# A change to a kernel

A Trainium2 kernel in Tile. Each change is traced through the code before it is run; then its result is given, and at the end why.

## The inputs

From the reference program:

~~~python
D_MODEL = 1024
BATCH = 1
SEQ = 512
DEPTH = 2
DEC_BATCH = 1
DEC_SEQ = 64
PAST_LEN = 256
CHUNK = 64
N_META = 16
D_RNN = D_MODEL
N_RNN_BLOCKS = 8
RNN_BLOCK = D_RNN // N_RNN_BLOCKS
CONV_W = 4
LRU_C = 8.0
N_HEADS = 8
HEAD_DIM = D_MODEL // (2 * N_HEADS)
V_DIM = 2 * HEAD_DIM
QK_W = N_HEADS * 2 * HEAD_DIM
D_ATT = N_HEADS * V_DIM
IN_COLS = 2 * D_RNN + 2 * QK_W + 2 * D_ATT + 2 * D_MODEL
Q_BLOCK = 128
ROPE_THETA = 10000.0
EPS = 1e-6
kernel_name = "hawk_diffattn_gated_stream_step"
F32 = jnp.float32
_drawn_inputs = setup_inputs
def setup_inputs(seed: int = 0) -> dict:
    key = jax.random.key(seed)
    ks = jax.random.split(key, 32)
    def nrm(k, shape, scale):
        return jax.random.normal(k, shape, F32) * scale
    u = jax.random.uniform(ks[12], (DEPTH, D_RNN), F32, 0.9, 0.999)
    return {
        "x_prompt": nrm(ks[0], (BATCH, SEQ, D_MODEL), 1.0),
        "x_sample": nrm(ks[1], (DEC_BATCH, DEC_SEQ, D_MODEL), 1.0),
        "cache_k": nrm(ks[2], (DEPTH, DEC_BATCH, PAST_LEN, N_HEADS, 2, HEAD_DIM), 1.0),
        "cache_v": nrm(ks[3], (DEPTH, DEC_BATCH, PAST_LEN, N_HEADS, V_DIM), 1.0),
        "state_conv": nrm(ks[4], (DEPTH, DEC_BATCH, CONV_W - 1, D_RNN), 1.0),
        "state_rnn": nrm(ks[5], (DEPTH, DEC_BATCH, D_RNN), 0.5),
        "meta_tokens": nrm(ks[6], (N_META, D_MODEL), 1.0),
        "norm_w": 1.0 + nrm(ks[7], (DEPTH, D_MODEL), 0.01),
        "w_in": nrm(ks[8], (DEPTH, D_MODEL, IN_COLS), D_MODEL ** -0.5),
        "conv_w": nrm(ks[9], (DEPTH, CONV_W, D_RNN), CONV_W ** -0.5),
        "conv_b": nrm(ks[10], (DEPTH, D_RNN), 0.01),
        "w_rg": nrm(ks[11], (DEPTH, N_RNN_BLOCKS, RNN_BLOCK, RNN_BLOCK), RNN_BLOCK ** -0.5),
        "b_rg": nrm(ks[13], (DEPTH, D_RNN), 0.01),
        "w_ig": nrm(ks[14], (DEPTH, N_RNN_BLOCKS, RNN_BLOCK, RNN_BLOCK), RNN_BLOCK ** -0.5),
        "b_ig": nrm(ks[15], (DEPTH, D_RNN), 0.01),
        "lru_lambda": jnp.log(u) - jnp.log1p(-u),
        "lambda_q1": nrm(ks[16], (DEPTH, HEAD_DIM), 0.1),
        "lambda_k1": nrm(ks[17], (DEPTH, HEAD_DIM), 0.1),
        "lambda_q2": nrm(ks[18], (DEPTH, HEAD_DIM), 0.1),
        "lambda_k2": nrm(ks[19], (DEPTH, HEAD_DIM), 0.1),
        "subln_w": 1.0 + nrm(ks[20], (DEPTH, V_DIM), 0.01),
        "w_proj_rnn": nrm(ks[21], (DEPTH, D_RNN, D_MODEL), D_RNN ** -0.5),
        "w_proj_att": nrm(ks[22], (DEPTH, D_ATT, D_MODEL), D_ATT ** -0.5),
        "w_out": nrm(ks[23], (DEPTH, D_MODEL, D_MODEL), D_MODEL ** -0.5),
        "final_norm_w": 1.0 + nrm(ks[24], (D_MODEL,), 0.01),
    }
def setup_inputs(seed=0):
    import zlib
    import numpy as np
    out = dict(_drawn_inputs(seed))
    spreads = {}
    factors = {'norm_w': 4.846,
     'b_rg': 8.0,
     'b_ig': 8.0,
     'lambda_q2': 2.682,
     'lambda_k2': 8.0,
     'subln_w': 8.0,
     'final_norm_w': 32.409,
     'cache_k': 8.0,
     'cache_v': 8.0,
     'conv_b': 4.622}
    for name, (base, spread) in spreads.items():
        noise = np.random.default_rng([zlib.crc32(name.encode()), seed]).standard_normal(out[name].shape)
        drawn = base * np.exp(spread * noise) if base else spread * noise
        out[name] = __import__('jax').numpy.asarray(drawn.astype(out[name].dtype))
    for name, factor in factors.items():
        out[name] = (out[name] * factor).astype(out[name].dtype)
    return out
~~~

## The kernel

This version passes the check below.

~~~python
import math
from contextlib import ExitStack
import numpy as np
import concourse.bass as bass
import concourse.tile as tile
from concourse import mybir
from concourse._compat import with_exitstack
import concourse._compat as _compat
def _warn_once_fixed(msg, *args, **kwargs):
    kwargs.pop("level", None)
    pass
_compat.warn_once_per_call_stack = _warn_once_fixed
_compat.log.warn_once_per_call_stack = _warn_once_fixed
try:
    import concourse.bass as _b
    _b.log.warn_once_per_call_stack = _warn_once_fixed
except Exception:
    pass
FT = mybir.dt.float32
FR = mybir.dt.float32r
BF = mybir.dt.bfloat16
I32 = mybir.dt.int32
AF = mybir.ActivationFunctionType
OP = mybir.AluOpType
AX = mybir.AxisListType
D = 1024
DEPTH = 2
NS, NM, NF = 64, 16, 512
T = NS + NM + NF
PAST = 256
NH = 8
KT = 8
EPS = 1e-6
XR, ZR, QO, KO, VO, ZA, GR, GA = [i * 1024 for i in range(8)]
TW = 596
ARENA = 46
POOL_LO = {("Z", 0), ("Z", 1), ("A", 0)}
MASKED = -3.0e38
def f32(ap):
    return ap.bitcast(FT)
def type_segments(l, c0, n):
    bounds = ((0, 64, "S"), (64, 80, "M"), (80, T, "F")) if l == 0 else ((0, 16, "M"), (16, 80, "S"), (80, T, "F"))
    out = []
    for a, b, t in bounds:
        lo, hi = max(a, c0), min(b, c0 + n)
        if lo < hi:
            out.append((lo, hi - lo, t, lo - a))
    return out
CANON = {"S": 0, "M": 64, "F": 80}
def canon_segments(l, c0, n):
    if l == 0:
        return [(c0, n, c0)]
    return [(a, m, CANON[t] + i) for a, m, t, i in type_segments(l, c0, n)]
def order_rnn():
    return ("ga0 ga1 ga2 ga3 ga4 ga5 ga6 ga7 xr0 zr0 xr1 zr1 xr2 zr2 xr3 zr3 xr4 zr4 pa0 pa1 xr5 zr5 pa2 "
            "xr6 zr6 pa3 xr7 zr7 pa4 pa5 pa6 pa7").split()
def block_order(l):
    out = [f"{x}{h}" for h in range(NH) for x in "ABVZ"] + order_rnn()
    for nm in ("gr", "pr") + (("out",) if l < DEPTH - 1 else ("outa", "outb")):
        out += [f"{nm}{j}" for j in range(KT)]
    return out
BLOCKS = [(l, nm) for l in range(DEPTH) for nm in block_order(0)]
@with_exitstack
def tile_kernel(ctx, tc, I, O):
    nc = tc.nc
    V, S, P, PE, SY = nc.vector, nc.scalar, nc.gpsimd, nc.tensor, nc.sync
    ctx.enter_context(tc.manual_schedule())
    def pool(name, **kw):
        return tc.tile_pool(name=name, bufs=1, reuse_waits="tile", **kw)
    cn = ctx.enter_context(pool("cn"))
    wp = ctx.enter_context(pool("wp"))
    sm = ctx.enter_context(pool("sm"))
    ar = ctx.enter_context(pool("ar"))
    dr = ctx.enter_context(tc.tile_pool(name="dr", bufs=1, space=bass.MemoryType.DRAM))
    ps = ctx.enter_context(pool("ps", space=bass.MemoryType.PSUM))
    def blk(name, dt=FT, w=T):
        return ar.tile([128, w], dt, name=name, tag="blk", bufs=ARENA)
    def ps_d():
        return ps.tile([128, 512], FT, name="pd", bufs=2)
    def ps_t():
        return ps.tile([128, 512], FT, name="pt", bufs=3)
    def ps_s():
        return ps.tile([128, 2, 512], FT, name="pss")
    def ps_o():
        return ps.tile([128, 512], FT, name="po")
    def small(name, n, dt=FT, bufs=2):
        return sm.tile([128, n], dt, name=name, bufs=bufs)
    seq, index = [], {}
    def add(key, *loads):
        index[key] = len(seq)
        seq.append(loads)
    for l in range(DEPTH):
        for nm in block_order(l):
            add((l, nm), I["w"][BLOCKS.index((l, nm.replace("outa", "out").replace("outb", "out")))])
    names = {n: k for k, n in index.items()}
    stg, wt = {}, {}
    def wdma(n):
        if n < len(seq):
            stg[n] = []
            for src in seq[n]:
                t = wp.tile([128, KT, 128], FT, name="stg", bufs=4)
                SY.dma_start(t, src)
                stg[n].append(t)
    def wparts(piece):
        n, q = divmod(piece, 2)
        k = slice(4 * q, 4 * q + 4)
        yield stg[n][0][:, k], wt[n][0][:, k], wt[n][1][:, k]
    def whi(piece):
        n, q = divmod(piece, 2)
        if n < len(seq):
            if q == 0:
                wt[n] = [wp.tile([128, KT, 128], FR, name=x, bufs=3) for x in ("wh", "wl")]
            for src, hi, lo in wparts(piece):
                S.activation(hi, src, AF.Copy)
    def wlo(piece, E=V):
        if piece < 2 * len(seq):
            for src, hi, lo in wparts(piece):
                E.tensor_tensor(lo, src, f32(hi), op=OP.subtract)
    deferred = []
    def later(f):
        deferred.append(f)
    def flush():
        fs = deferred[:]
        deferred.clear()
        for f in fs:
            f()
    def after_units(n, f):
        later(f if n == 1 else lambda: after_units(n - 1, f))
    active = []
    def step():
        for g in list(active):
            try:
                next(g)
            except StopIteration:
                active.remove(g)
    upto = {}
    def ahead(f, last, *x):
        for i in range(upto[f], last + 1):
            f(i, *x)
        upto[f] = max(upto[f], last + 1)
    def dense(key, xs, evac, cols, hook=None, banks=(ps_d, ps_d)):
        n = index[key]
        single = len(cols) == 1
        ahead(wdma, n + 3 + single)
        wh, wl = wt[n]
        xh, xl = xs
        for hf, (c0, m) in enumerate(cols):
            p = banks[hf]()
            i = 0
            for k in range(KT):
                for a, b in ((wh, xh), (wh, xl), (wl, xh)):
                    PE.matmul(p[:, :m], a[:, k], b[k][:, c0:c0 + m], start=(i == 0), stop=(i == 23))
                    i += 1
            flush()
            if hook:
                hook(hf)
            evac(hf, c0, m, p)
            step()
            if single:
                ahead(whi, 2 * n + 5)
            ahead(wlo, 2 * n + (5 if single else hf + 3), P if (key[1][0], hf) in POOL_LO and key[1][1] != "0" else V)
            ahead(whi, 2 * n + (6 if single else hf + 4))
        del wt[n]
    ALL = [(0, 296), (296, 296)]
    def live(l):
        return ALL if l == 0 else [(16, 288), (304, 288)]
    prm = cn.tile([128, 218], FT, name="prm")
    S.dma_start(prm[:, :16], I["prm"][:, :16])
    ones = cn.tile([128, 128], FT, name="ones")
    V.memset(ones, 1.0)
    xk = [blk("xk") for _ in range(KT)]
    for n in range(2):
        stg[n] = [wp.tile([128, KT, 128], FT, name="stg", bufs=4)]
    for k in range(KT):
        if k % 2 == 0:
            SY.dma_start(stg[0][0][:, k:k + 2], seq[0][0][:, k:k + 2])
        SY.dma_start(xk[k], I["x"][k])
        if k % 2 == 0:
            SY.dma_start(stg[1][0][:, k:k + 2], seq[1][0][:, k:k + 2])
    wdma(2)
    ident = cn.tile([128, 128], FT, name="ident")
    SY.dma_start(ident, I["ident"])
    wdma(3)
    rcs = cn.tile([128, 2, T], FT, name="rcs")
    rc, rs = rcs[:, 0], rcs[:, 1]
    rb = cn.tile([128, T], FT, name="rb")
    def load_rope(l, q):
        q.dma_start(rcs, I["rope"][l])
    load_rope(0, SY)
    SY.dma_start(prm[:, 16:], I["prm"][:, 16:])
    lamin = blk("lamin", w=512).rearrange("p (a l d) -> p a l d", a=4, l=DEPTH)
    SY.dma_start(lamin, bass.AP(tensor=I["lam"].tensor, offset=I["lam"].offset, ap=[[0, 128], [1, 512]]))
    msk = cn.tile([128, 416], BF, name="msk")
    SY.dma_start(msk, I["msk"])
    MAGIC = 0x5F3759DF
    def rsqrt(x, n, E=V):
        y = small("ny", 8)[:, :n]
        a = small("na", 8)[:, :n]
        b = small("nb", 8)[:, :n]
        E.tensor_scalar(y.bitcast(I32), x.bitcast(I32), -0.5, float(MAGIC), op0=OP.mult, op1=OP.add)
        E.tensor_scalar(b, x, -0.5, None, op0=OP.mult)
        for _ in range(3):
            E.tensor_tensor(a, y, y, op=OP.mult)
            E.tensor_tensor(a, a, b, op=OP.mult)
            if E is V:
                E.scalar_tensor_tensor(y, a, 1.5, y, op0=OP.add, op1=OP.mult)
            else:
                E.tensor_scalar(a, a, 1.5, None, op0=OP.add)
                E.tensor_tensor(y, y, a, op=OP.mult)
        return y
    TILES = [(80 + 128 * i, 128) for i in range(4)] + [(0, 80)]
    def rstd(ss, n=5, E=V):
        v = small("v5", 5)[:, :n]
        E.tensor_scalar(v, ss, 1.0 / D, EPS, op0=OP.mult, op1=OP.add)
        return rsqrt(v, n, E)
    def sums(xs, tiles, p=None, between=None):
        p = p or ps_t()
        for t, (c, n) in enumerate(tiles):
            for i, x in enumerate(xs):
                PE.matmul(p[:n, t:t + 1], x[:, c:c + n], ones[:, 0:1], start=(i == 0), stop=(i == len(xs) - 1))
        full = [t for t, (c, n) in enumerate(tiles) if n == 128]
        assert full == list(range(len(full)))
        if len(full) == len(tiles):
            return rstd(p[:, :len(tiles)], len(tiles))
        ss = small("ssl", 5)[:, :len(tiles)]
        V.memset(ss, 1.0)
        V.tensor_copy(ss[:, :len(full)], p[:, :len(full)])
        for t in range(len(full), len(tiles)):
            n = tiles[t][1]
            V.tensor_copy(ss[:n, t:t + 1], p[:n, t:t + 1])
        if between:
            between()
        return rstd(ss, len(tiles))
    def set_rb(y, E=V, pm=None):
        pf = ps_t()
        pm = (pm or ps_t())[:, 128:208]
        for t, (c, n) in enumerate(TILES):
            dg = sm.tile([128, 128], FT, name="dg", bufs=3)
            E.tensor_scalar(dg[:n, :n], ident[:n, :n], y[:n, t:t + 1], None, op0=OP.mult)
            p = pf[:, 128 * t:128 * t + 128] if t < 4 else pm[:, :n]
            PE.matmul(p, ones[:n, :], dg[:n, :n], start=True, stop=True)
            if t == 1:
                S.activation(rb[:, 80:336], pf[:, :256], AF.Copy)
        S.activation(rb[:, 336:], pf[:, 256:], AF.Copy)
        S.activation(rb[:, :80], pm[:, :80], AF.Copy)
    def scale_rope():
        V.tensor_tensor(rc, rc, rb, op=OP.mult)
        V.tensor_tensor(rs, rs, rb, op=OP.mult)
    hsp = [[I["x"][k] for k in range(KT)], dr.tile([KT, 128, T], FT, name="hsp1")]
    hb = cn.tile([128, 32], FT, name="hb")
    spc = cn.tile([128, 2, 16], FT, name="spc")
    lm = cn.tile([128, 8], FT, name="lm")
    def norm_w(l, j): return prm[:, 8 * l + j:8 * l + j + 1]
    def conv_w(l, k, j): return prm[:, 16 + 32 * l + 8 * k + j:16 + 32 * l + 8 * k + j + 1]
    def conv_b(l, j): return prm[:, 80 + 8 * l + j:80 + 8 * l + j + 1]
    def state_rnn(l, j): return prm[:, 144 + 8 * l + j:144 + 8 * l + j + 1]
    def state_conv(l, k, j): return prm[:, 160 + 24 * l + 8 * k + j:160 + 24 * l + 8 * k + j + 1]
    def half_brg(l, j): return hb[:, 8 * l + j:8 * l + j + 1]
    def half_big(l, j): return hb[:, 16 + 8 * l + j:16 + 8 * l + j + 1]
    def sp_m4(l, j): return spc[:, 0, 8 * l + j:8 * l + j + 1]
    def sp_p2(l, j): return spc[:, 1, 8 * l + j:8 * l + j + 1]
    def neg_lam(l): return lm[:, 4 + l:5 + l]
    def sub_w(l): return lm[:, 6 + l:7 + l]
    lam_init = [0.8 - 0.6 * math.exp(-0.3 * l) for l in range(DEPTH)]
    def parameter_steps():
        yield
        lsc = blk("lsc", w=64)
        for l in range(DEPTH):
            for c in range(2):
                V.scalar_tensor_tensor(lsc, lamin[:, 2 * c, l], 1.0, lamin[:, 2 * c + 1, l], op0=OP.mult, op1=OP.mult,
                                       accum_out=lm[:, 2 * c + l:2 * c + l + 1])
        sp = blk("sp", w=64).rearrange("p (a b) -> p a b", a=4)
        lamb = prm[:, 128:144]
        S.activation(lm[:, 0:4], lm[:, 0:4], AF.Exp)
        S.activation(sp[:, 0], lamb, AF.Abs)
        S.activation(sp[:, 0], sp[:, 0], AF.Exp, scale=-1.0)
        P.tensor_tensor(lm[:, 4:6], lm[:, 2:4], lm[:, 0:2], op=OP.subtract)
        for l in range(DEPTH):
            P.tensor_scalar(lm[:, 4 + l:5 + l], lm[:, 4 + l:5 + l], -lam_init[l], None, op0=OP.add)
            P.tensor_scalar(lm[:, 6 + l:7 + l], prm[:, 208 + l:209 + l], 0.5 * (1.0 - lam_init[l]), None, op0=OP.mult)
        for _ in range(8):
            yield
        V.tensor_scalar(sp[:, 1], sp[:, 0], 2.0, None, op0=OP.add)
        V.reciprocal(sp[:, 1], sp[:, 1])
        V.tensor_tensor(sp[:, 0], sp[:, 0], sp[:, 1], op=OP.mult)
        yield
        V.tensor_tensor(sp[:, 1], sp[:, 0], sp[:, 0], op=OP.mult)
        V.tensor_scalar(sp[:, 2], sp[:, 1], 2.0 / 17, 2.0 / 15, op0=OP.mult, op1=OP.add)
        for c in (13, 11, 9, 7, 5, 3, 1):
            yield
            V.tensor_tensor(sp[:, 2], sp[:, 2], sp[:, 1], op=OP.mult)
            V.tensor_scalar(sp[:, 2], sp[:, 2], 2.0 / c, None, op0=OP.add)
        yield
        V.tensor_tensor(sp[:, 2], sp[:, 2], sp[:, 0], op=OP.mult)
        V.tensor_scalar(sp[:, 3], lamb, -1.0, 0.0, op0=OP.mult, op1=OP.max)
        V.tensor_tensor(sp[:, 2], sp[:, 2], sp[:, 3], op=OP.add)
        yield
        V.tensor_scalar(spc[:, 0], sp[:, 2], -4.0, None, op0=OP.mult)
        V.tensor_scalar(spc[:, 1], sp[:, 2], 2.0, None, op0=OP.mult)
        V.tensor_scalar(hb, prm[:, 96:128], 0.5, None, op0=OP.mult)
    def split(x, c0=0, name="s", hi_in=None, lo_in=None):
        hi, lo = (hi_in or blk)(name + "h", FR), (lo_in or blk)(name + "l", FR)
        S.activation(hi[:, c0:], x[:, c0:], AF.Copy)
        later(lambda: V.tensor_tensor(lo[:, c0:], x[:, c0:], f32(hi[:, c0:]), op=OP.subtract))
        return hi, lo
    hwh, hwl = [blk("hwh", FR) for _ in range(KT)], [blk("hwl", FR) for _ in range(KT)]
    first, second = [ps_d(), ps_d()], ps_s()
    banks = [first, [second[:, 0], second[:, 1]]]
    idle = sm.tile([128, 1], FT, name="idle")
    S.activation(idle, ones[:, :1], AF.Copy)
    po = ps_o()
    for _ in range(10):
        PE.matmul(po[:, :128], ones, ones, start=True, stop=True)
    acc0 = blk("acc")
    for n in range(2):
        wt[n] = [wp.tile([128, KT, 128], FR, name=x, bufs=3) for x in ("wh", "wl")]
    def first_parts(n, k):
        kk = slice(k, k + 2)
        S.activation(wt[n][0][:, kk], stg[n][0][:, kk], AF.Copy)
        V.tensor_tensor(wt[n][1][:, kk], stg[n][0][:, kk], f32(wt[n][0][:, kk]), op=OP.subtract)
    def third_parts():
        wlo(4)
        wlo(5, P)
    for k in range(KT):
        if k % 2 == 0:
            first_parts(0, k)
        S.activation(hwh[k], xk[k], AF.Copy, scale=norm_w(0, k))
        V.scalar_tensor_tensor(hwl[k], xk[k], norm_w(0, k), f32(hwh[k]), op0=OP.mult, op1=OP.subtract)
        if k % 2 == 0:
            first_parts(1, k)
        sq = acc0 if k == 0 else blk("sq")
        S.activation(sq, xk[k], AF.Square)
        if 0 < k < KT - 1:
            P.tensor_tensor(acc0, acc0, sq, op=OP.add)
        if k == KT - 1:
            whi(4)
            whi(5)
            pm0 = ps_t()
            y0 = sums([acc0, sq], TILES, pm0, third_parts)
        for n in range(2):
            for i, (a, b) in enumerate(((0, hwh), (0, hwl), (1, hwh))):
                for hf, (c0, m) in enumerate(ALL):
                    PE.matmul(banks[n][hf][:, :m], wt[n][a][:, k], b[k][:, c0:c0 + m], start=(k == 0 and i == 0),
                              stop=(k == KT - 1 and i == 2))
    xk = None
    del wt[0], wt[1]
    wdma(4)
    upto.update({wdma: 5, wlo: 6, whi: 6})
    def head_steps(l, h, at, shared, QF, KF, kcv, vT, gate, oa):
        AM, qlz, vt, vm = shared
        n_keys = 336 if l == 0 else 320
        kc, cv = kcv[:, :PAST], kcv[:, PAST:].rearrange("p (t e) -> p t e", t=2)
        ks = [at.tile([128, PAST + T], FR, name=f"ks{c}") for c in range(2)]
        qs = [blk(f"qs{c}", FR) for c in range(2)]
        a, b = slice(0, 64), slice(64, 128)
        for c, own in enumerate((a, b)):
            S.activation(ks[c][own, :PAST], kc[own], AF.Copy)
        def cache_lows():
            V.tensor_tensor(ks[0][b, :PAST], kc[a], f32(ks[0][a, :PAST]), op=OP.subtract)
            V.tensor_tensor(ks[1][a, :PAST], kc[b], f32(ks[1][b, :PAST]), op=OP.subtract)
        later(cache_lows)
        yield
        def build(c):
            own, oth = (a, b) if c == 0 else (b, a)
            S.activation(ks[c][own, PAST:], KF[own, :T], AF.Copy)
            S.activation(qs[c][own], QF[own, :T], AF.Copy, scale=0.125)
            S.activation(qs[c][oth], QF[own, :T], AF.Copy, scale=0.125)
            def lows():
                V.tensor_tensor(ks[c][oth, PAST:], KF[own, :T], f32(ks[c][own, PAST:]), op=OP.subtract)
                V.scalar_tensor_tensor(qlz[c][own], QF[own, :T], 0.125, f32(qs[c][own]), op0=OP.mult, op1=OP.subtract)
            later(lows)
        Z = at.tile([128, 2, 5], FT, name="Z", bufs=2)
        ss = at.tile([128, 5], FT, name="ss", bufs=2)
        P.memset(Z, 1.0)
        P.memset(ss, 1.0)
        AT, PT, pcs = {}, {}, {}
        def scores(p, slot, c, q0, nq, k0, n, mask):
            nn = max(n, 256)
            PE.matmul(p[:nq, slot, :nn], qs[c][:, q0:q0 + nq], ks[c][:, k0:k0 + nn], start=True, stop=False)
            if mask == "S":
                PE.matmul(p[:nq, slot, :n], msk[:, :80], msk[:, 80:80 + n], start=False, stop=False)
            PE.matmul(p[:nq, slot, :nn], qlz[c][:, q0:q0 + nq], ks[c][:, k0:k0 + nn], start=False, stop=True)
        def combine(i, nq, n):
            rz = at.tile([128, 1], FT, name="rz", bufs=2)
            V.reciprocal(rz[:nq], Z[:nq, 1, i:i + 1])
            V.scalar_tensor_tensor(rz[:nq], rz[:nq], neg_lam(l)[:nq], Z[:nq, 0, i:i + 1], op0=OP.mult, op1=OP.mult)
            AT[i] = blk("AT")
            if i == 4:
                P.memset(AT[i][:, n:384], 0.0)
            p0, p1 = pcs[i, 0], pcs[i, 1]
            V.scalar_tensor_tensor(AT[i][:nq, :n], p1[:nq, :n], rz[:nq], p0[:nq, :n], op0=OP.mult, op1=OP.add)
            if i < 4:
                later(lambda: S.activation(AM[:, i, :NM], AT[i][:, :NM], AF.Copy))
        def S_step(i, c=None):
            if i < 4:
                q0, nq, k0, n, mask = 80 + 128 * i, 128, PAST + 64, 16 + 128 * (i + 1), "F"
            else:
                q0, nq, k0, n, mask = 0, 80, 0, n_keys, "S" if l == 0 else None
            p = ps_s()
            nm = at.tile([128, 2], FT, name="nm", bufs=2)
            if c is None:
                for cc in range(2):
                    scores(p, cc, cc, q0, nq, k0, n, mask)
                if mask == "F":
                    V.memset(p[:64, :, n - 64:n], MASKED)
                V.tensor_reduce(nm[:nq], p[:nq, :, :n], axis=AX.X, op=OP.max, negate=True)
                for cc in range(2):
                    pcs[i, cc] = blk("P")
                    S.activation(pcs[i, cc][:nq, :n], p[:nq, cc, :n], AF.Exp, bias=nm[:nq, cc:cc + 1],
                                 accum_out=Z[:nq, cc, i:i + 1])
                later(lambda: combine(i, nq, n))
            else:
                scores(p, 0, c, q0, nq, k0, 264, None)
                scores(p, 1, c, q0, nq, k0 + 264, 264, None)
                V.memset(p[:64, 1, 200:264], MASKED)
                V.tensor_reduce(nm[:, :1], p[:, :, :264], axis=AX.XY, op=OP.max, negate=True)
                pcs[i, c] = blk("P")
                S.activation(pcs[i, c][:, :528].rearrange("p (a b) -> p a b", a=2), p[:, :, :264], AF.Exp,
                             bias=nm[:, :1], accum_out=Z[:, c, i:i + 1])
                if c == 1:
                    later(lambda: combine(i, 128, 528))
        def T_step(i):
            n = 128 * (i + 1)
            V.transpose(AB[:, 2 * i * (i + 1):2 * (i + 1) * (i + 2)].rearrange("p a b -> p (a b)"), AT[i][:, 16:16 + n])
        def T_sample():
            A = AT[4]
            pa = ps_t()
            for j in range(3):
                PE.transpose(pa[:, 80 * j:80 * j + 80], A[:80, 128 * j:128 * (j + 1)], ident[:80, :80])
            PT[4] = at.tile([128, 3, 80], FT, name="PT4")
            S.activation(PT[4].rearrange("p a b -> p (a b)"), pa[:, :240], AF.Copy)
        def PV_step(i, p):
            nq = 128 if i < 4 else 80
            if i < 4:
                j0 = i * (i + 1) // 2
                o = p[:, :128]
                PE.matmul(o, PM, vm[:, i], start=True, stop=False)
                for j in range(i + 1):
                    PE.matmul(o, PT[0][:, j0 + j], vt[:, j], start=False, stop=(j == i))
            else:
                t = PT[4]
                for j in range(2):
                    PE.matmul(p[:nq, :128], t[:, j], cv[:, j], start=(j == 0), stop=False)
                PE.matmul(p[:nq, :128], t[:, 2], vt[:, 4], start=False, stop=True)
            S.activation(oraw[:nq, i], p[:nq, :128], AF.Copy)
            sq = at.tile([128, 128], FT, name="sq")
            S.activation(sq[:nq], oraw[:nq, i], AF.Square, accum_out=ss[:nq, i:i + 1])
        build(0)
        yield
        build(1)
        yield
        S_step(3, 0)
        yield
        S_step(3, 1)
        kv = at.tile([128, 19, 32], FT, name="kv")
        kvd = dr.tile([608, 128], FT, name=f"kv{l}{h}")
        V.transpose(kv.rearrange("p a b -> p (a b)"), vT)
        SY.dma_start(O["new_k"][l, h], KF[:, :T])
        SY.dma_start(O["new_v"][l, h], vT[:, :T])
        yield
        S_step(2)
        yield
        for g in range(4):
            r = slice(32 * g, 32 * g + 32)
            SY.dma_start(kvd.rearrange("(b i) c -> i b c", i=32)[:, :, r], kv[r])
        S_step(1)
        AB = at.tile([128, 40, 32], FT, name="AB")
        T_step(3)
        yield
        S_step(0)
        T_step(2)
        yield
        SY.dma_start(vt[:, 0:4], kvd[80:T].rearrange("(j p) e -> p j e", p=128))
        SY.dma_start(vt[:80, 4], kvd[:80])
        for i in range(4):
            SY.dma_start(vm[32 * i:32 * i + NM, i], kvd[64:80])
        S_step(4)
        T_step(1)
        yield
        T_step(0)
        yield
        PM = at.tile([128, 128], FT, name="PM")
        pm = ps_t()
        PE.transpose(pm[:, :128], AM.rearrange("p a b -> p (a b)"), ident)
        S.activation(PM, pm[:, :128], AF.Copy)
        pd = dr.tile([32, 40, 4, 32], FT, name=f"pd{l}{h}")
        for g in range(4):
            SY.dma_start(pd[:, :, g], AB[32 * g:32 * g + 32])
        T_sample()
        yield
        PT[0] = at.tile([128, 10, 128], FT, name="PT")
        for g in range(4):
            SY.dma_start(PT[0][32 * g:32 * g + 32], pd.rearrange("r (j m) q t -> r j m (q t)", m=4)[:, :, g])
        yield
        yield
        yield
        oraw = at.tile([128, 5, 128], FT, name="oraw")
        P.memset(oraw[64:, 4], 0.0)
        PV_step(3, ps_o())
        PV_step(2, ps_t())
        yield
        PV_step(1, ps_o())
        PV_step(0, ps_t())
        yield
        PV_step(4, ps_t())
        rz0 = at.tile([128, 5], FT, name="rz0", bufs=2)
        V.reciprocal(rz0, Z[:, 0])
        yield
        v = at.tile([128, 5], FT, name="vv", bufs=2)
        P.tensor_tensor(v, ss, rz0, op=OP.mult)
        P.tensor_tensor(v, v, rz0, op=OP.mult)
        P.tensor_scalar(v, v, 1.0 / 128, EPS, op0=OP.mult, op1=OP.add)
        y = rsqrt(v, 5, P)
        P.tensor_tensor(y, y, rz0, op=OP.mult)
        yield
        on = oraw
        P.tensor_tensor(on[:, 0:4], oraw[:, 0:4], y[:, 0:4].unsqueeze(2).to_broadcast([128, 4, 128]), op=OP.mult)
        P.tensor_scalar(on[:80, 4], oraw[:80, 4], y[:80, 4:5], None, op0=OP.mult)
        yield
        yield
        yield
        ob = at.tile([128, 20, 32], FT, name="ob")
        V.transpose(ob.rearrange("p a b -> p (a b)"), on.rearrange("p a b -> p (a b)"))
        yield
        od = dr.tile([32, 20, 4, 32], FT, name=f"od{l}{h}")
        for g in range(4):
            SY.dma_start(od[:, :, g], ob[32 * g:32 * g + 32])
        yield
        zg = gate()
        o = oa[h] = blk("oa")
        c0 = 0 if l == 0 else 16
        ov = od.rearrange("r (i a) q t -> r i a (q t)", a=4)
        for g in range(4):
            SY.dma_start(o[32 * g:32 * g + 32, 80:].rearrange("r (i t) -> r i t", t=128), ov[:, :4, g])
        SY.dma_start(o[:, c0:80], ov[:, 4, :, :80 - c0].rearrange("r a t -> a r t"))
        yield
        yield
        V.scalar_tensor_tensor(o[:, c0:], o[:, c0:], sub_w(l), zg[:, c0:], op0=OP.mult, op1=OP.mult)
    def head(l, h, at, shared, hw, oa, hook, after):
        kcv = at.tile([128, 512], FT, name="kcv", bufs=3)
        SY.dma_start(kcv, I["cache"][l, h])
        vT, zt, zg = [None] * 3
        xc, xs, QK = {}, {}, {}
        def evac_qk(x):
            def evac(hf, c0, m, p):
                if hf == 0:
                    xc[x], xs[x] = blk("xc", w=608), blk("xs")
                for a, n, cc in canon_segments(l, c0, m):
                    V.tensor_tensor(xc[x][:, cc:cc + n], p[:, a - c0:a - c0 + n], rc[:, a:a + n], op=OP.mult)
                    V.tensor_tensor(xs[x][:, cc:cc + n], p[:, a - c0:a - c0 + n], rs[:, a:a + n], op=OP.mult)
                if hf == 1:
                    after_units(1, swap)
            def swap():
                r = blk("xr")
                for g in range(4):
                    SY.dma_start(r[32 * (g ^ 1):32 * (g ^ 1) + 32, :T], xs[x][32 * g:32 * g + 32, :T])
                P.memset(xc[x][:, T:], 0.0)
                def rotated():
                    QK[x] = xc[x]
                    P.tensor_tensor(xc[x][:, :T], xc[x][:, :T], r[:, :T], op=OP.add)
                after_units(1, rotated)
            return evac
        evac_a, evac_b = evac_qk(0), evac_qk(1)
        def evac_v(hf, c0, m, p):
            nonlocal vT
            if hf == 0:
                vT = blk("vT", w=608)
                P.memset(vT[:, T:], 0.0)
            for a, n, cc in canon_segments(l, c0, m):
                V.tensor_tensor(vT[:, cc:cc + n], p[:, a - c0:a - c0 + n], rb[:, a:a + n], op=OP.mult)
        def evac_z(hf, c0, m, p):
            nonlocal zt, zg
            if hf == 0:
                zt, zg = blk("zt"), blk("zg")
            silu(zt, zg, c0, m, p)
        if l == 0 and h == 0:
            def rb_now(hf):
                if hf == 0:
                    set_rb(y0, V, pm0)
                    ahead(whi, 7)
                    ahead(wlo, 6)
                    active.append(parameter_steps())
                else:
                    scale_rope()
            dense((l, f"V{h}"), hw, evac_v, ALL, rb_now, (ps_o, ps_t))
            for i, (c0, m) in enumerate(ALL):
                evac_a(i, c0, m, banks[0][i])
            for i, (c0, m) in enumerate(ALL):
                evac_b(i, c0, m, banks[1][i])
        elif hook:
            held = []
            def hold(hf, c0, m, p):
                held.append((hf, c0, m, p))
            def evac_ab(hf, c0, m, p):
                hold(hf, c0, m, p)
                if hf == 0:
                    after()
                    for x in held[:2]:
                        evac_a(*x)
                else:
                    for x in held[2:]:
                        evac_b(*x)
            dense((l, f"A{h}"), hw, hold, ALL, hook)
            two = ps_s()
            dense((l, f"B{h}"), hw, evac_ab, ALL, None, (lambda: two[:, 0], lambda: two[:, 1]))
            dense((l, f"V{h}"), hw, evac_v, ALL)
        else:
            dense((l, f"A{h}"), hw, evac_a, ALL)
            dense((l, f"B{h}"), hw, evac_b, ALL)
            dense((l, f"V{h}"), hw, evac_v, ALL)
        def evac_zs(hf, *x):
            evac_z(hf, *x)
            if hf == 1:
                active.append(head_steps(l, h, at, shared, QK[0], QK[1], kcv, vT, lambda: zg, oa))
        dense((l, f"Z{h}"), hw, evac_zs, live(l), None, (ps_o, ps_t) if l == 0 and h == 0 else (ps_d, ps_d))
    def silu(zt, zg, c0, m, p):
        cs = slice(c0, c0 + m)
        V.tensor_tensor(zt[:, cs], p[:, :m], rb[:, cs], op=OP.mult)
        S.activation(zg[:, cs], zt[:, cs], AF.Tanh, scale=0.5)
        later(lambda: V.scalar_tensor_tensor(zg[:, cs], zg[:, cs], 1.0, zt[:, cs], op0=OP.add, op1=OP.mult))
    def rnn_steps(l, j, xb, zg, orr, NSt, rp):
        def rblk(name, dt=FT):
            return rp.tile([128, TW], dt, name=name, tag="r", bufs=9)
        gw = rp.tile([128, 2, 128], FT, name="gw", bufs=2)
        SY.dma_start(gw, I["gw"][l, j])
        xc = rblk("xc")
        P.tensor_scalar(xc, xb[:, 0:TW], conv_w(l, 0, j), conv_b(l, j), op0=OP.mult, op1=OP.add)
        P.tensor_copy(NSt[:, 0, j:24:8], xb[:, 528:531])
        P.tensor_copy(NSt[:, 1, j:24:8], xb[:, 595:598])
        for k in range(1, 4):
            yield
            V.scalar_tensor_tensor(xc, xb[:, k:k + TW], conv_w(l, k, j), xc, op0=OP.mult, op1=OP.add)
        yield
        gh = rp.tile([128, 2, 128], FR, name="gh", bufs=2)
        gl = rp.tile([128, 2, 128], FR, name="gl", bufs=2)
        xh, xl = rblk("xh", FR), rblk("xl", FR)
        S.activation(xh, xc, AF.Copy)
        S.activation(gh, gw, AF.Copy)
        P.tensor_tensor(gl, gw, f32(gh), op=OP.subtract)
        yield
        V.tensor_tensor(xl, xc, f32(xh), op=OP.subtract)
        yield
        tg = []
        for g, bias in ((0, half_brg(l, j)), (1, half_big(l, j))):
            p = ps_s()
            for i, (w, x) in enumerate(((gh, xh), (gh, xl), (gl, xh))):
                for hf in range(2):
                    PE.matmul(p[:, hf, :298], w[:, g], x[:, 298 * hf:298 * hf + 298], start=(i == 0), stop=(i == 2))
            t = rblk(f"tg{g}")
            S.activation(t.rearrange("p (a b) -> p a b", a=2), p[:, :, :298], AF.Tanh, bias=bias, scale=0.5)
            tg.append(t)
            yield
        v, u = tg
        e, q, a = rblk("e"), rblk("q"), v
        S.activation(e, v, AF.Exp, bias=sp_m4(l, j), scale=sp_m4(l, j))
        S.activation(v, v, AF.Tanh, bias=sp_p2(l, j), scale=sp_p2(l, j))
        S.activation(q, v, AF.Sqrt)
        V.scalar_tensor_tensor(u, u, 1.0, xc, op0=OP.add, op1=OP.mult)
        yield
        V.scalar_tensor_tensor(a, e, 1.0, v, op0=OP.add, op1=OP.mult)
        P.tensor_scalar(a, a, -1.0, 1.0, op0=OP.mult, op1=OP.add)
        yield
        V.scalar_tensor_tensor(e, e, 1.0, q, op0=OP.add, op1=OP.mult)
        yield
        V.scalar_tensor_tensor(u, e, 0.5, u, op0=OP.mult, op1=OP.mult)
        hs = e
        yield
        V.tensor_tensor_scan(hs[:, 0:528], a[:, 0:528], u[:, 0:528], 0.0, op0=OP.mult, op1=OP.add)
        V.tensor_tensor_scan(hs[:, 531:595], a[:, 531:595], u[:, 531:595], state_rnn(l, j), op0=OP.mult, op1=OP.add)
        P.tensor_copy(NSt[:, 0, 24 + j:25 + j], hs[:, 527:528])
        P.tensor_copy(NSt[:, 1, 24 + j:25 + j], hs[:, 594:595])
        yield
        o = orr[j] = rp.tile([128, T], FT, name="or", bufs=4) if j < 4 else blk("or")
        for c, n, t0 in (((0, 64, 531), (64, 528, 0)) if l == 0 else ((16, 64, 531), (80, 512, 16))):
            V.scalar_tensor_tensor(o[:, c:c + n], hs[:, t0:t0 + n], 0.5, zg[:, c:c + n], op0=OP.mult, op1=OP.mult)
    def split_steps(xs, out, c0, name, per=1, elsewhere=()):
        for i in range(KT):
            out[i] = split(xs[i], c0, name, *elsewhere[2 * i:2 * i + 2])
            xs[i] = None
            if i % per == per - 1:
                yield
    hw = (hwh, hwl)
    hook = after = None
    for l in range(DEPTH):
        last = l == DEPTH - 1
        lc0 = 0 if l == 0 else 16
        oa, orr = [None] * KT, [None] * KT
        oas, ors = [None] * KT, [None] * KT
        ats = ExitStack()
        at = ats.enter_context(pool(f"at{l}"))
        AM = at.tile([128, 4, 32], FT, name="AM")
        qlz = [at.tile([128, T], FR, name=f"qlz{c}") for c in range(2)]
        vt = at.tile([128, 5, 128], FT, name="vt")
        vm = at.tile([128, 4, 128], FT, name="vm")
        for x in (AM, f32(qlz[0][64:]), f32(qlz[1][:64]), vt[64:, 4], vm):
            P.memset(x, 0.0)
        shared = (AM, qlz, vt, vm)
        for h in range(NH):
            head(l, h, at, shared, hw, oa, hook, after)
            hook = after = None
        tga = [None] * KT
        ready, rp, rps = [], None, ExitStack()
        NSt = None
        def chains():
            done, since = 0, 99
            while done < KT:
                since += 1
                if ready and since >= 4:
                    active.append(rnn_steps(l, *ready.pop(0), orr, NSt, rp))
                    done, since = done + 1, 0
                yield
        for nm in order_rnn():
            j = int(nm[2:])
            if nm.startswith("ga"):
                def evac(hf, c0, m, p):
                    if hf == 0:
                        tga[j] = blk("tg")
                    cs = slice(c0, c0 + m)
                    V.tensor_tensor(tga[j][:, cs], p[:, :m], rb[:, cs], op=OP.mult)
                    S.activation(tga[j][:, cs], tga[j][:, cs], AF.Tanh, scale=0.5)
                dense((l, nm), hw, evac, live(l))
            elif nm.startswith("pa"):
                if nm == "pa0":
                    assert all(x is not None for x in oas)
                    flush()
                    oax = ([x[0] for x in oas], [x[1] for x in oas])
                    oas = None
                def evac(hf, c0, m, p):
                    cs = slice(c0, c0 + m)
                    V.scalar_tensor_tensor(tga[j][:, cs], tga[j][:, cs], 1.0, p[:, :m], op0=OP.add, op1=OP.mult)
                dense((l, nm), oax, evac, live(l))
            elif nm.startswith("xr"):
                base = {"M": 3, "F": 19, "S": 534}
                xb = blk("xb", w=600)
                P.memset(xb[:, 0:3], 0.0)
                P.memset(xb[:, 598:600], 0.0)
                for k in range(3):
                    P.tensor_copy(xb[:, 531 + k:532 + k], state_conv(l, k, j))
                def evac(hf, c0, m, p):
                    for a, n, ty, i in type_segments(l, c0, m):
                        V.tensor_tensor(xb[:, base[ty] + i:base[ty] + i + n], p[:, a - c0:a - c0 + n], rb[:, a:a + n],
                                        op=OP.mult)
                dense((l, nm), hw, evac, ALL)
            else:
                zt, zg = None, None
                def evac(hf, c0, m, p):
                    nonlocal_z(hf)
                    silu(zz[0], zz[1], c0, m, p)
                zz = [None, None]
                def nonlocal_z(hf):
                    if hf == 0:
                        zz[0], zz[1] = blk("zt"), blk("zg")
                dense((l, nm), hw, evac, live(l))
                ready.append((j, xb, zz[1]))
            if rp is None and not active:
                ats.close()
                rp = rps.enter_context(pool(f"rp{l}"))
                NSt = rp.tile([128, 2, 32], FT, name="NSt")
                active.append(chains())
                active.append(split_steps(oa, oas, lc0, "oa", 1, [
                    lambda n, dt, i=i: rp.tile([128, T], dt, name=f"{n}{i}") for i in range(3)]))
        del oax
        tgr = [None] * KT
        stage = 0
        for j in range(KT):
            def evac(hf, c0, m, p):
                if hf == 0:
                    tgr[j] = blk("tg")
                cs = slice(c0, c0 + m)
                V.tensor_tensor(tgr[j][:, cs], p[:, :m], rb[:, cs], op=OP.mult)
                S.activation(tgr[j][:, cs], tgr[j][:, cs], AF.Tanh, scale=0.5)
            dense((l, f"gr{j}"), hw, evac, live(l))
            if stage == 0 and not active:
                stage = 1
                SY.dma_start(O["states"][l], NSt)
                active.append(split_steps(orr, ors, lc0, "or", 2, [
                    lambda n, dt: rp.tile([128, TW], dt, name=n, tag="r", bufs=9)[:, :T]] * 8))
        assert stage == 1
        assert not active
        flush()
        orx = ([x[0] for x in ors], [x[1] for x in ors])
        mh, ml = [], []
        for j in range(KT):
            def evac(hf, c0, m, p):
                if hf == 0:
                    mh.append(blk("mh", FR))
                    ml.append(blk("ml", FR))
                cs = slice(c0, c0 + m)
                x, y = tgr[j], tga[j]
                V.scalar_tensor_tensor(x[:, cs], x[:, cs], 1.0, p[:, :m], op0=OP.add, op1=OP.mult)
                V.tensor_tensor(y[:, cs], x[:, cs], y[:, cs], op=OP.add)
                S.activation(mh[j][:, cs], y[:, cs], AF.Copy, scale=0.5)
                lo = (lambda y, hi, lo: lambda: V.scalar_tensor_tensor(lo, y, 0.5, f32(hi), op0=OP.mult, op1=OP.subtract))(
                    y[:, cs], mh[j][:, cs], ml[j][:, cs])
                later(lo)
            dense((l, f"pr{j}"), orx, evac, live(l))
        flush()
        rps.close()
        acc = blk("acc")
        if not last:
            load_rope(l + 1, SY)
        hos = {}
        def load_h(part, j):
            if j == KT:
                part, j = part + 1, 0
            if part < (2 if last else 1):
                hos[part, j] = blk("ho")
                c0, m = ((16, 320), (336, 256))[part] if last else (0, T)
                SY.dma_start(hos[part, j][:, c0:c0 + m], hsp[l][j][:, c0:c0 + m])
        load_h(0, 0)
        if not last:
            hwh, hwl = [], []
            for j in range(KT):
                load_h(0, j + 1)
                hn = blk("hn")
                def evac(hf, c0, m, p):
                    place = {"S": 16, "M": 0, "F": 80}
                    for a, n, ty, i in type_segments(0, c0, m):
                        d = place[ty] + i
                        V.tensor_tensor(hn[:, d:d + n], p[:, a - c0:a - c0 + n], hos[0, j][:, a:a + n], op=OP.add)
                    if hf == 0:
                        hwh.append(blk("hwh", FR))
                        hwl.append(blk("hwl", FR))
                    cs = slice(c0, c0 + m)
                    S.activation(hwh[j][:, cs], hn[:, cs], AF.Copy, scale=norm_w(l + 1, j))
                    lo = (lambda lo, x, hi, j: lambda: V.scalar_tensor_tensor(
                        lo, x, norm_w(l + 1, j), f32(hi), op0=OP.mult, op1=OP.subtract))(
                        hwl[j][:, cs], hn[:, cs], hwh[j][:, cs], j)
                    later(lo)
                    if hf == 1:
                        SY.dma_start(hsp[l + 1][j], hn)
                        if j == 0:
                            S.activation(acc, hn, AF.Square)
                        else:
                            sq = blk("sq")
                            S.activation(sq, hn, AF.Square)
                            (P if j < KT - 1 else V).tensor_tensor(acc, acc, sq, op=OP.add)
                dense((l, f"out{j}"), (mh, ml), evac, ALL)
            flush()
            hw = (hwh, hwl)
            yy = []
            def after():
                set_rb(yy[0])
                scale_rope()
            def hook(hf, acc=acc):
                if hf == 0:
                    yy.append(sums([acc], TILES))
        else:
            fin = ctx.enter_context(pool("fin"))
            Y = fin.tile([128, 5, D], FT, name="Y")
            fw = prm[:, 210:218]
            parts = [(16, 320, [(0, 80), (1, 208), (4, 16)]), (336, 256, [(2, 336), (3, 464)])]
            def to_tokens(j, x, tiles):
                p = ps_t()
                for i, (t, c) in enumerate(tiles):
                    n = 64 if t == 4 else 128
                    PE.transpose(p[:n, 128 * i:128 * (i + 1)], x[:, c:c + n], ident)
                t = tiles[0][0]
                S.activation(Y[:, t:t + 2, 128 * j:128 * (j + 1)], p[:, :256].rearrange("p (a b) -> p a b", b=128), AF.Copy)
                if len(tiles) == 3:
                    V.tensor_copy(Y[:64, 4, 128 * j:128 * (j + 1)], p[:64, 256:384])
            def token_step(j, x, tiles):
                to_tokens(j, x, tiles)
                yield
            def scale_out(t, y, i, E, q, c):
                n = 64 if t == 4 else 128
                if E is S:
                    S.activation(Y[:n, t, c], Y[:n, t, c], AF.Copy, scale=y[:n, i:i + 1])
                else:
                    E.tensor_scalar(Y[:n, t, c], Y[:n, t, c], y[:n, i:i + 1], None, op0=OP.mult)
                dst = O["y_prompt"][0, 128 * t:128 * (t + 1), c] if t < 4 else O["y_sample"][0][:, c]
                q.dma_start(dst, Y[:n, t, c])
            def first_out(xs, tiles):
                yield
                y = sums(xs, [(c, 64 if t == 4 else 128) for t, c in tiles])
                yield
                for i, (t, c) in enumerate(tiles):
                    scale_out(t, y, i, V, SY, slice(0, D))
                    yield
            for part, (c0, m, tiles) in enumerate(parts):
                acc = blk("acc")
                xs = [acc]
                for j in range(KT):
                    load_h(part, j + 1)
                    hn, hx = blk("hn"), blk("hx")
                    def evac(hf, c0, m, p):
                        cs = slice(c0, c0 + m)
                        V.tensor_tensor(hn[:, cs], p[:, :m], hos[part, j][:, cs], op=OP.add)
                        V.tensor_scalar(hx[:, cs], hn[:, cs], fw[:, j:j + 1], None, op0=OP.mult)
                        if j == 0:
                            S.activation(acc[:, cs], hn[:, cs], AF.Square)
                        else:
                            sq = blk("sq")
                            S.activation(sq[:, cs], hn[:, cs], AF.Square)
                            if j < KT - 1:
                                P.tensor_tensor(acc[:, cs], acc[:, cs], sq[:, cs], op=OP.add)
                            else:
                                xs.append(sq)
                    dense((l, f"out{'ab'[part]}{j}"), (mh, ml), evac, [(c0, m)])
                    if part == 0 or j < KT - 1:
                        active.append(token_step(j, hx, tiles))
                if part == 0:
                    active.append(first_out(xs, tiles))
            y = sums(xs, [(c, 128) for t, c in tiles])
            to_tokens(KT - 1, hx, tiles)
            for g in range(2):
                c = slice(512 * g, 512 * g + 512)
                scale_out(2, y, 0, V, SY, c)
                scale_out(3, y, 1, S, P, c)
_OUTS = [("y_prompt", (1, 512, 1024)), ("y_sample", (1, 64, 1024)), ("new_k", (DEPTH, NH, 128, T)),
         ("new_v", (DEPTH, NH, 128, T)), ("states", (DEPTH, 128, 2, 32))]
def _constants():
    half = 32
    inv = (np.float32(1.0) / np.power(np.float32(10000.0), np.arange(half, dtype=np.float32) / np.float32(half),
                                      dtype=np.float32)).astype(np.float32)
    pos = np.concatenate([NM + PAST + np.arange(NS), np.arange(NM + NF)]).astype(np.float32)
    ang = (inv[:, None] * pos[None, :]).astype(np.float32)
    rope = np.stack([np.tile(np.cos(ang), (4, 1)), np.tile(np.sin(ang), (4, 1))]).astype(np.float32)
    rope[1].reshape(2, 2, 32, -1)[:, 1] *= np.float32(-1.0)
    order = np.concatenate([np.arange(NS, NS + NM), np.arange(NS), np.arange(NS + NM, T)])
    rope = np.stack([rope, rope[:, :, order]]).transpose(0, 2, 1, 3)
    msk = np.zeros((128, 416), np.float32)
    msk[0, 0:64] = -3.0e38
    msk[1, 64:80] = -3.0e38
    msk[0, 80 + 320:80 + 336] = 1.0
    msk[1, 80:80 + 320] = 1.0
    return {"ident": np.eye(128, dtype=np.float32), "rope": rope, "msk": msk.astype(mybir.dt.np(BF))}
def _layout(inputs):
    x = {k: np.asarray(v) for k, v in inputs.items()}
    def channels(a):
        return a.reshape(-1, 8, 128).transpose(2, 0, 1).reshape(128, -1)
    def block(l, nm):
        j = int(nm[-1])
        src = {"pa": "w_proj_att", "pr": "w_proj_rnn", "ou": "w_out"}.get(nm[:2], "w_in")
        base = {"A": QO, "B": KO, "V": VO, "Z": ZA, "ga": GA, "xr": XR, "zr": ZR, "gr": GR}.get(nm[:-1], 0)
        c = base + 128 * j
        return x[src][l][:, c:c + 128].reshape(KT, 128, 128).transpose(1, 0, 2)
    tokens = np.concatenate([x["x_sample"][0], x["meta_tokens"], x["x_prompt"][0]])
    ck = x["cache_k"][:, 0].transpose(0, 2, 3, 4, 1).reshape(DEPTH, NH, 128, PAST)
    cv = x["cache_v"][:, 0].transpose(0, 2, 1, 3).reshape(DEPTH, NH, 2, 128, 128).transpose(0, 1, 3, 2, 4)
    prm = [channels(x[n]) for n in ("norm_w", "conv_w", "conv_b", "b_rg", "b_ig", "lru_lambda", "state_rnn", "state_conv")]
    return {
        "x": tokens.T.reshape(KT, 128, T),
        "w": np.stack([block(l, nm) for l, nm in BLOCKS]),
        "cache": np.concatenate([ck, cv.reshape(DEPTH, NH, 128, 256)], axis=3),
        "prm": np.concatenate(prm + [x["subln_w"].T, channels(x["final_norm_w"])], axis=1),
        "gw": np.stack([x["w_rg"], x["w_ig"]], axis=3),
        "lam": np.stack([x[n] for n in ("lambda_q1", "lambda_k1", "lambda_q2", "lambda_k2")]).reshape(1, -1),
    }
def kernel(**inputs):
    import concourse.bacc as bacc
    from concourse.bass_utils import run_bass_kernel_spmd as run
    nc = bacc.Bacc("TRN2", target_bir_lowering=False, num_devices=1)
    arrays, I, O = {}, {}, {}
    data = _layout(inputs)
    data.update(_constants())
    for name, a in data.items():
        a = np.ascontiguousarray(a)
        arrays[f"in_{name}_dram"] = a
        I[name] = nc.dram_tensor(f"in_{name}_dram", a.shape, mybir.dt.from_np(a.dtype), kind="ExternalInput").ap()
    for name, shape in _OUTS:
        O[name] = nc.dram_tensor(f"out_{name}_dram", shape, FT, kind="ExternalOutput").ap()
    with tile.TileContext(nc) as tc:
        tile_kernel(tc, I, O)
    r = run(nc, [arrays], core_ids=[0])
    o = {name: r.results[0][f"out_{name}_dram"].reshape(shape) for name, shape in _OUTS}
    tokens = {n: o[n].transpose(0, 3, 1, 2)[:, None] for n in ("new_k", "new_v")}
    states = o["states"][..., :24].reshape(DEPTH, 128, 2, 3, KT).transpose(2, 0, 3, 4, 1).reshape(2, DEPTH, 1, 3, 1024)
    ends = o["states"][..., 24:].transpose(2, 0, 3, 1).reshape(2, DEPTH, 1, 1024)
    out = [o["y_prompt"], o["y_sample"]]
    for t, c in enumerate((slice(NS, T), slice(0, NS))):
        k, v = tokens["new_k"][:, :, c], tokens["new_v"][:, :, c]
        out += [k.reshape(k.shape[:4] + (2, 64)), v, states[t], ends[t]]
    return tuple(np.ascontiguousarray(a) for a in out)
~~~

## The check

Each version is built for the chip and then run in the instruction-level simulator with its race detector on. The run must end, and the outputs must be finite and agree with the reference within bounds. A version can fail by a data race, a semaphore race, a deadlock, NaN or inf, wrong values, a read of memory that it has not written, or a refusal by the build. The simulator fills memory that was never written with NaN and refuses most reads of bytes that still belong to an earlier tile. Tile gives a tile its slot at its first write; tiles of one tag take their slots in the order in which the code first writes them, while other ready work may be reordered; a deadlock over slots is found when the kernel is built.

## Change 1, to the kernel above

~~~diff
--- before.py
+++ after.py
@@ -155,10 +155,13 @@
             if hook:
                 hook(hf)
             evac(hf, c0, m, p)
+            E = P if (key[1][0], hf) in POOL_LO and key[1][1] != "0" else V
+            if E is P:
+                ahead(wlo, 2 * n + (5 if single else hf + 3), P)
             step()
             if single:
                 ahead(whi, 2 * n + 5)
-            ahead(wlo, 2 * n + (5 if single else hf + 3), P if (key[1][0], hf) in POOL_LO and key[1][1] != "0" else V)
+            ahead(wlo, 2 * n + (5 if single else hf + 3))
             ahead(whi, 2 * n + (6 if single else hf + 4))
         del wt[n]
     ALL = [(0, 296), (296, 296)]
@@ -450,6 +453,7 @@
         build(1)
         yield
         S_step(3, 0)
+        yield
         yield
         S_step(3, 1)
         kv = at.tile([128, 19, 32], FT, name="kv")
~~~

### Trace

1. Hunk 1 (`dense`): for keys in `POOL_LO`, the `wlo` piece on `P` is emitted before `step()` instead of after it. It touches `stg`, `wh`, `wl` (tags with bufs 4, 3, 3) and the `upto[wlo]` counter. Hunk 2 (`head_steps`): one more bare `yield` between `S_step(3, 0)` and `S_step(3, 1)`. Every later segment of a head moves one unit; this touches the tags of `at` with small `bufs`, `pss`, and the arena.

2. Hunk 1: are the moved operands written? `wlo` piece 2n+hf+3 reads `wh` of that piece. At hf=0, piece 2n+3 had its `whi` emitted by `ahead(whi, 2 * n + (... hf + 4))` in block n-1, hf=1: 2(n-1)+5 = 2n+3. At hf=1, piece 2n+4 had its `whi` at hf=0 of block n. Both are earlier than the moved line. `stg[n+2]` was loaded by `ahead(wdma, n + 3 + single)`.

3. Does the second `ahead(wlo, ...)` then repeat the piece on V? `upto[f] = max(upto[f], last + 1)` makes `range` empty. The keys with `single` are "outa"/"outb", whose first letter is "o", so they are not in `POOL_LO`. The operands are unchanged and in SBUF, so Pool remains legal. Hunk 1 alters only Pool's queue order.

4. Hunk 2: number the segments by `next()`. Call unit 0 the unit of Z hf=1 in head h, where the generator is appended and first run. Before: 0 ks cache copies; 1 Z/ss memsets and build(0); 2 build(1); 3 S(3,0); 4 S(3,1); 5 S(2); 6 S(1); 7 S(0); 8 S(4); 9 T(0); 10 PM; 11 PT; 12, 13 empty; 14 PV 3,2; 15 PV 1,0; 16 PV(4), rz0; 17 `v = ss*rz0`. After: 0 to 3 stay, 4 is empty, and all others are one later, so S(4) is 9, PV(4) 17, and the use of `ss` 18.

5. A head is four `dense` calls of two column halves, so the next head's segment k runs in unit k+8, and head h+2's in unit k+16. `step()` walks `active` oldest first. Pairs where both segments lie after the new `yield` keep their distance: `vt` is written at 9+8=17 by the next head, and head h's PV(4) at 17 precedes it in that unit. The same holds for `oraw`, `AB` and `PM`. Among the pairs at risk are those that join an early segment (0 to 3) of a later head with a late one of an earlier head.

6. `qlz`: the next head's build(0) is at unit 9, and its lows are deferred to the following flush. Head h's S(4) in unit 9 is emitted earlier, so this order remains.

7. `ks{c}` (bufs 1): head h+1 segment 0 writes `ks[c][own, :PAST]` on Scalar in unit 8. Before, head h's S(4) was emitted first in unit 8. Now S(4) is in unit 9, so the new tile's first write is emitted ahead of the old tile's last reader. Is this already a cycle? The reader is on PE; its inputs `qs`, `qlz` and the `pss` bank freed by S(0)'s Exp all come from instructions ahead of the blocked copies. Engine queues alone could get through, with Scalar waiting on PE; a strictly sequential allocation could not.

8. `ss` (bufs 2): head h+2 runs `P.memset(ss, 1.0)` in unit 1+16 = 17. Its slot belongs to head h. Head h's last reader is `P.tensor_tensor(v, ss, rz0, op=OP.mult)`, now in unit 18 (before: 17, and head h first in the list). The memset needs the old tile released, and the release needs that Pool instruction, which is behind the memset in the same Pool queue. With h=0, heads 0, 1 and 2 suffice: the memset for head 2 is emitted one unit before head 0's read. The Trainium skill describes the GpSimd queue as strict FIFO, so the later instruction cannot overtake. That is a cycle, not a delay.

9. Could reordering save it? The kernel enters `tc.manual_schedule()`, so the written order is the order issued; how far the builder would hoist is not printed. The read depends on `rz0` from unit 17 on Vector, so it would have to jump the memset on Pool.

10. `kcv` (bufs 3): head h+3's load is emitted before unit 17's dense, while head h's `cv` is read by PV(4) in unit 17. That blocks SyncE behind a PE read emitted later, a third place of the same kind.

11. Weighing: hunk 1 is sound. Hunk 2 breaks three exactly fitted reuse distances; `ks` comes first in order and may already be refused by slot allocation, and `ss` closes on itself on Pool. Waits guard reuse, so stale reads and races are less likely than a cycle. The forecast is a slot deadlock found at the build.

Verdict before the run: it deadlocks (chance of passing: 5 in 100).

### Result

The version deadlocked.

~~~text
DeadlockException: Deadlock detected!
Tile ss_1503 (needed by I-1505, InstMemset from kernel.py::378) is waiting for a slot of tag 'ss' (without tag= or offset=, a tile's tag is its name) of pool 'at0' (bufs=2); all of that tag's slots are held by ss_1013, ss_599.
If the tiles on a line above must be live at the same time, raise bufs= for their tag or give some of them another tag.
  line 967, in kernel: with tile.TileContext(nc) as tc:
~~~

## Trying a fix

Step 8 found it: `ss_1503`, needed by `I-1505`, is head 2's tile, while `ss_599` and `ss_1013` are those of heads 0 and 1. Dropping one bare `yield` before `oraw` restores the last read to unit 17, and `cv`'s to unit 16, covering step 10.

~~~diff
--- before.py
+++ after.py
@@ -496,5 +496,4 @@
         for g in range(4):
             SY.dma_start(PT[0][32 * g:32 * g + 32], pd.rearrange("r (j m) q t -> r j m (q t)", m=4)[:, :, g])
-        yield
         yield
         yield
~~~

Head 0 again emits its `ss` read in unit 17 before head 2's memset, and the number of segments is the original one. No memory is added. `S_step(4)` stays in unit 9, behind the next head's `ks` copies in unit 8. Its PE inputs precede those copies, so that wait should resolve. Later-held `qs`, `vT` and `P` blocks in the arena are the smaller risk. Chance of passing: 85 in 100.

The patched version passed the check.

The run confirms that, with the segments from `S_step(3, 1)` to the `PT` load still one unit later, removing one `yield` ahead of `oraw` is enough; the patched version was not run on a chip. The patch cures the fault. It gives up one of the three units between the `PT` load and `PV_step(3, ps_o())`; both parts of the change stay. `bufs=3` for `ss` is another place to mend, not proven here.

## Why change 1 failed

A tile of a tag whose slots are all held can be written only after the last use of an older one, and on one in-order queue that use has to be emitted first. The rule comes from the allocator's message and the emission order under `tc.manual_schedule()`. Before the change, `step()` protected the two `ss` lines by walking `active` oldest first within the shared unit 17.

On a chip. The build stops while the instructions are being ordered, so no program exists and nothing reaches a chip.

The trace in hindsight. The verdict was right, and step 8 decided it: its units 17 and 18 recount correctly.

Step 10 has the order of emission right, but its "a third place of the same kind" is false if it means a cycle: the `kcv` load waits on SyncE for PE, and `PV_step(4, ps_t())` needs no later SyncE instruction, so no queue closes on itself as with `ss` (not run alone). The patched version has that read in unit 16, before the load anyway.

Step 11's "may already be refused" about `ks` did not happen: the patched version, with `S_step(4)` still in unit 9 after the next head's first `ks` write in unit 8, builds.

Step 9 left open how far the builder would hoist; the result shows that no reordering saved this version.

To carry over. When a `yield` is added to staggered generators under a manual schedule, recount for each tag with few slots whether the old tile's last reader is still emitted before the new tile's first write, above all when both are on the same queue. Across queues a reader that is emitted later is only waited for, unless something it needs stands behind the blocked write, as `ks` shows here.
